# A change to a kernel

A Trainium2 kernel in Tile for eight cores. Each change is traced through the code before it is run; then its result is given, and at the end why.

## The inputs

From the reference program:

~~~python
D_MODEL = 1024
BATCH = 1
SEQ = 512
DEPTH = 1
CHUNK = 64
PLE_DIM = 256
EPS = 1e-6
D_SGU = 1024
SGU_BLOCK = 128
SGU_HEADS = 8
SGU_HEAD_DIM = D_SGU // SGU_HEADS
D_CONV = 1024
CONV_WIDTH = 31
D_POOL = 1024
POOL_WINDOWS = (2, 4, 8, 16)
POOL_GROUPS = len(POOL_WINDOWS)
POOL_GROUP_DIM = D_POOL // POOL_GROUPS
N_BRANCH = 3
D_IN = 2 * D_SGU + 2 * D_CONV + D_POOL + N_BRANCH * D_MODEL
SPLITS = (2 * D_SGU, 2 * D_SGU + 2 * D_CONV, 2 * D_SGU + 2 * D_CONV + D_POOL)
D_FF = -(-8 * D_MODEL // (3 * 256)) * 256
kernel_name = "hybrid_sgu_conformer_pool_block"
_drawn_inputs = setup_float32
def setup_float32(seed: int = 0) -> dict:
    key = jax.random.key(0)
    ks = jax.random.split(key, 32)
    f32 = jnp.float32
    def nrm(k, shape, scale):
        return jax.random.normal(k, shape, f32) * scale
    def gain(k, shape):
        return 1.0 + 0.05 * jax.random.normal(k, shape, f32)
    L = DEPTH
    return {
        "x": nrm(ks[0], (BATCH, SEQ, D_MODEL), 1.0),
        "p": nrm(ks[1], (DEPTH, BATCH, SEQ, PLE_DIM), 1.0),
        "g_mix_pre": gain(ks[2], (L, D_MODEL)),
        "w_in": nrm(ks[3], (L, D_MODEL, D_IN), D_MODEL ** -0.5),
        "w_sgu_s": nrm(ks[4], (L, SGU_HEADS, SGU_BLOCK, SGU_BLOCK), SGU_BLOCK ** -0.5),
        "b_sgu_s": 1.0 + 0.1 * jax.random.normal(ks[5], (L, SGU_HEADS, SGU_BLOCK), f32),
        "g_sgu_v": gain(ks[6], (L, D_SGU)),
        "b_sgu_v": nrm(ks[7], (L, D_SGU), 0.02),
        "w_sgu_out": nrm(ks[8], (L, D_SGU, D_MODEL), D_SGU ** -0.5),
        "w_dw": nrm(ks[9], (L, CONV_WIDTH, 1, D_CONV), CONV_WIDTH ** -0.5),
        "b_dw": nrm(ks[10], (L, D_CONV), 0.02),
        "g_conv_ln": gain(ks[11], (L, D_CONV)),
        "b_conv_ln": nrm(ks[12], (L, D_CONV), 0.02),
        "w_conv_out": nrm(ks[13], (L, D_CONV, D_MODEL), D_CONV ** -0.5),
        "w_pool": nrm(ks[14], (L, POOL_GROUPS, POOL_GROUP_DIM, POOL_GROUP_DIM), POOL_GROUP_DIM ** -0.5),
        "s_pool": 1.0 + 0.1 * jax.random.normal(ks[15], (L, D_POOL), f32),
        "w_pool_out": nrm(ks[16], (L, D_POOL, D_MODEL), D_POOL ** -0.5),
        "w_out": nrm(ks[17], (L, D_MODEL, D_MODEL), D_MODEL ** -0.5),
        "g_mix_post": gain(ks[18], (L, D_MODEL)),
        "g_ffn_pre": gain(ks[19], (L, D_MODEL)),
        "w_ffn_in": nrm(ks[20], (L, D_MODEL, 2 * D_FF), D_MODEL ** -0.5),
        "w_ffn_out": nrm(ks[21], (L, D_FF, D_MODEL), D_FF ** -0.5),
        "g_ffn_post": gain(ks[22], (L, D_MODEL)),
        "w_ple": nrm(ks[23], (L, PLE_DIM, D_MODEL), PLE_DIM ** -0.5),
        "w_ple_gate": nrm(ks[24], (L, D_MODEL, D_MODEL), D_MODEL ** -0.5),
    }
def setup_float32(seed=0):
    import zlib
    import numpy as np
    out = dict(_drawn_inputs(seed))
    spreads = {}
    factors = {'g_sgu_v': 3.367, 'b_sgu_v': 8.0, 'b_dw': 3.926, 'g_conv_ln': 2.706, 'b_conv_ln': 8.0}
    for name, (base, spread) in spreads.items():
        noise = np.random.default_rng([zlib.crc32(name.encode()), seed]).standard_normal(out[name].shape)
        drawn = base * np.exp(spread * noise) if base else spread * noise
        out[name] = __import__('jax').numpy.asarray(drawn.astype(out[name].dtype))
    for name, factor in factors.items():
        out[name] = (out[name] * factor).astype(out[name].dtype)
    return out
def setup_inputs():
    return {k: jnp.asarray(v).astype(jnp.bfloat16) for k, v in setup_float32(0).items()}
~~~

## The kernel

This version passes the check below. Parts that the changes do not touch are left out, as marked.

~~~python
import numpy as np
import ml_dtypes
from concourse import bass, mybir
BF = mybir.dt.bfloat16
F32 = mybir.dt.float32
I32 = mybir.dt.int32
A = mybir.AluOpType
AF = mybir.ActivationFunctionType
E = mybir.EngineType
X = mybir.AxisListType.X
S8 = ("core_a", "core_b", "hbm")
EPS = 1e-6
def input_shard_spec():
    return {
        "w_sgu_s": (None, S8, None, None),
        "b_sgu_s": (None, S8, None),
        "g_sgu_v": (None, S8),
        "b_sgu_v": (None, S8),
        "w_sgu_out": (None, None, ("core_a", "core_b")),
        "w_dw": (None, None, None, S8),
        "b_dw": (None, S8),
        "g_conv_ln": (None, S8),
        "b_conv_ln": (None, S8),
        "w_conv_out": (None, None, ("core_a", "core_b")),
        "w_pool": (None, ("core_a", "core_b"), None, "hbm"),
        "s_pool": (None, S8),
        "w_pool_out": (None, None, ("core_a", "core_b")),
        "w_ffn_out": (None, S8, None),
    }
def pool_tables():
    tab = np.zeros((8, 128, 3, 128), np.float32)
    j = np.arange(128)[:, None]
    i = np.arange(128)[None, :]
    for core in range(8):
        w = 2 ** (1 + core // 2)
        band = ((j <= i) & (j > i - w)).astype(np.float32)
        eye = (i == j).astype(np.float32)
        tab[core, :, 0] = band / np.minimum(i + 1, w) - eye
        tab[core, :, 1] = band / w - eye
        tab[core, :, 2] = (j - 128 > i - w).astype(np.float32) / w
    return tab
def kernel(tc, ins, outs):
    nc = tc.nc
    V, S, G, T, D = nc.vector, nc.scalar, nc.gpsimd, nc.tensor, nc.sync
    out = outs[0]
    groups = [list(range(8))]
    idx = np.arange(128)
    eye_d = nc.inline_tensor(np.eye(128, dtype=np.float32).astype(ml_dtypes.bfloat16), name="eye_d")
    m4_d = nc.inline_tensor(np.tile(np.eye(32, dtype=np.float32), (4, 1)).astype(ml_dtypes.bfloat16), name="m4_d")
    mask_d = nc.inline_tensor((idx[:, None] % 32 == idx[None, :] % 32).astype(np.float32), name="mask_d")
    sel_d = nc.inline_tensor((idx[:, None] == idx[None, :32]).astype(np.float32), name="sel_d")
    band_d = nc.inline_tensor(pool_tables().astype(ml_dtypes.bfloat16), name="band_d")
    with (
        tc.sbuf_pool(name="sb", bufs=1) as sb,
        tc.psum_pool(name="pm", bufs=6) as pm,
        tc.psum_pool(name="pt", bufs=2) as pt,
        tc.manual_schedule(engines={E.PE, E.Activation, E.DVE, E.Pool, E.SP}),
    ):
        shared = {"fs0": "win4", "fs1": "hsh", "wfo": "hnT", "fgT": "hg0", "h1T": "hg1", "fr0": "ut", "fr1": "vh", "fr2": "mx", "zg0": "mx", "zg1": "th", "z1": "zh", "fg0": "cb", "fg1": "csq",
                  "og20": "ut", "og0": "vh", "og21": "cbT", "og1": "w31", "zt": "xsq0", "zq": "xsq1", "vt": "tg", "pw": "xt2",
                  **{f"f{c}1{i}": f"f{c}0{i}" for c in "tg" for i in range(3)},
                  "bandr": "xt0", "ga": "w_conv_out", "ur": "xt3", "rB": "zh", "wple0": "xt0", "wple1": "xt1", "wpg7": "xt3",
                  **{f"wpg{i}": f"win{s}" for i, s in enumerate((2, 3, 1, 0, 5, 6, 7))}}
        def tile(shape, dt, name):
            return sb.tile(shape, dt, name=name, tag=shared.get(name, name))
        def bank(name):
            return pm.tile([128, 512], F32, name=name, tag="mm")
        def tbank(name):
            return pt.tile([128, 1024], BF, name=name, tag="tp")
        def sbank(name):
            return pt.tile([128, 512], F32, name=name, tag="tp")
        vst_all = tile([128, 8, 8], F32, "vst_all")
        cst_all = tile([128, 8, 8], F32, "cst_all")
        yc_all = tile([128, 8, 256], BF, "yc_all")
        ya_all = tile([128, 8, 256], BF, "ya_all")
        yb_all = tile([128, 8, 256], BF, "yb_all")
        mg_all = [tile([128, 8, 64], BF, f"mg_all{h}") for h in range(2)]
        hn_all = [tile([128, 8, 256], BF, f"hn_all{h}") for h in range(2)]
        f_all = [tile([128, 8, 256], BF, f"f_all{h}") for h in range(2)]
        r2_all = tile([128, 8, 32], F32, "r2_all")
        out_all = [tile([128, 8, 256], BF, f"out_all{h}") for h in range(2)]
        xt = [tile([128, 1024], BF, f"xt{t}") for t in range(4)]
        eye = tile([128, 128], BF, "eye")
        prm = tile([64, 128], BF, "prm")
        gpre = tile([8, 128], BF, "gpre")
        m4 = tile([128, 32], BF, "m4")
        xin = lambda t: ins["x"][0, t * 128:(t + 1) * 128, :]
        epsx = tile([128, 1], F32, "epsx")
        V.memset(epsx[:], EPS)
        scr = tile([128, 1], F32, "scr")
        G.memset(prm[:], 0.0)
        bcr = tile([128, 128], BF, "bcr")
        G.memset(bcr[:], 0.0)
        D.dma_start(out=xt[0][:], in_=xin(0))
        S.dma_start(out=eye[:], in_=eye_d[:, :])
        S.dma_start(out=xt[1][:], in_=xin(1))
        S.dma_start(out=gpre[:], in_=ins["g_mix_pre"][0].rearrange("(a b) -> a b", a=8))
        S.activation(scr[:], epsx[:], AF.Sqrt)
        S.dma_start(out=prm[0:31, :], in_=ins["w_dw"][0, :, 0, :])
        for r, k in ((31, "b_dw"), (32, "g_conv_ln"), (33, "b_conv_ln"), (34, "g_sgu_v"), (35, "b_sgu_v"),
# ... lines 101 to 106 left out
        def load_in(s):
            if s >= 4:
                win[s] = tile([128, 8, 256], BF, f"win{s}")
                D.dma_start(out=win[s][:], in_=w_in_v[:, :, bass.ds((pid // 2) * 256 + s * 1024, 256)])
            else:
                win[s] = tile([128, 8, 128], BF, f"win{s}")
                D.dma_start(out=win[s][:], in_=w_in_v[:, :, bass.ds(pid * 128 + s * 1024, 128)])
# ... lines 114 to 123 left out
        D.dma_start(out=bsB[:], in_=ins["b_sgu_s"][0].to_broadcast([128, 128]))
        mask = tile([128, 128], F32, "mask")
        D.dma_start(out=mask[:], in_=mask_d[:, :])
        sel = tile([128, 32], F32, "sel")
        D.dma_start(out=sel[:], in_=sel_d[:, :])
# ... lines 129 to 134 left out
        wbr, gq, big = {}, {}, {}
        xo = tile([128, 2, 256], BF, "xo")
        po = tile([32, 2, 256], BF, "po")
        FK = (128, 128, 96)
        def load(dst, src, after=None):
            d = D.dma_start(out=dst, in_=src)
            if after is not None:
                tc.add_manual_dep(d.ins, after.ins.name,
                                  mybir.DependencyInfo(mybir.DependencyClass.Sync, mybir.DependencyReason.DATA),
                                  reason="keep the queues free for the exchanges")
        def load_branch(k, after=None):
            wbr[k] = tile([128, 8, 256], BF, k)
            load(wbr[k][:], ins[k][0].rearrange("(j p) n -> p j n", p=128), after)
        def load_own(h, after=None):
            load(xo[:, h, :], ins["x"][0, bass.ds(pid * 64 + h * 32, 32), :].rearrange("t (q f) -> q t f", q=4), after)
        def load_p(h, after=None):
            load(po[:, h, :], ins["p"][0, 0, bass.ds(pid * 64 + h * 32, 32), :], after)
        g3r = tile([8, 128], BF, "g3r")
        g3T = tile([128, 8], F32, "g3T")
        def load_gain(k, after=None):
            gq[k] = tile([128, 256], BF, "q_" + k)
            load(gq[k][:], ins[k][0].rearrange("(q f) -> q f", q=4).unsqueeze(1).to_broadcast([4, 32, 256]), after)
        def load_wo(i, after=None):
            if i == 0:
                big["wo"] = tile([128, 8, 1024], BF, "wo")
            load(big["wo"][:, i * 2:(i + 1) * 2],
                 ins["w_out"][0, i * 256:(i + 1) * 256].rearrange("(j p) n -> p j n", p=128), after)
        def load_wfi(s, after=None):
            if s == 0:
                big["wfi"] = tile([128, 2, 8, 352], BF, "wfi")
            load(big["wfi"][:, s], ins["w_ffn_in"][0].rearrange("(j p) n -> p j n", p=128)
                 [:, :, bass.ds(pid * 352 + s * 2816, 352)], after)
        def load_wfo(after=None):
            big["wfo"] = tile([128, 3, 1024], BF, "wfo")
            load(big["wfo"][:, 0:2], ins["w_ffn_out"][0, 0:256].rearrange("(i p) n -> p i n", p=128), after)
            load(big["wfo"][0:96, 2], ins["w_ffn_out"][0, 256:352])
        epsq = tile([128, 4], F32, "epsq")
        for i, e in enumerate((EPS, 4 * EPS, EPS / 4, EPS)):
            V.memset(epsq[:, i:i + 1], e)
        ones = tile([128, 128], BF, "ones")
        V.memset(ones[:], 1.0)
# ... lines 176 to 188 left out
        def warm(n):
            b = sbank("warm")
            for _ in range(n):
                T.matmul(b[:, 0:128], ones[:], ones[:], start=True, stop=True)
        prmT = tile([128, 48], F32, "prmT")
        col = lambda o: prmT[:, o:o + 1]
# ... lines 195 to 198 left out
        diag = tile([128, 4, 128], BF, "diag")
        rB = tile([128, 512], BF, "rB")
        warm(20)
        def x_square(t):
            if t % 2:
                S.activation(xsq[0][:], xt[t][:], AF.Square, scale=1.0 / 32, accum_out=ssq[:, t:t + 1])
            else:
                V.scalar_tensor_tensor(xsq[1][:], xt[t][:], 1.0 / 1024, xt[t][:], A.mult, A.mult,
                                       accum_out=ssq[:, t:t + 1])
        def x_trans(xp, t):
            for i in (2, 0, 3, 1):
                for j in (2 * i, 2 * i + 1):
                    T.matmul(xp[i][:, (j % 2) * 256 + (t % 2) * 128:(j % 2) * 256 + (t % 2 + 1) * 128],
                             xt[t][:, j * 128:(j + 1) * 128], eye[:], start=True, stop=True)
        def x_evac_v(h, xp, i):
            V.tensor_tensor(hnT[:, 2 * i:2 * i + 2, h * 256:(h + 1) * 256], xp[i][:].rearrange("p (a b) -> p a b", a=2),
                            prmT[:, 40 + 2 * i:42 + 2 * i].unsqueeze(2).to_broadcast([128, 2, 256]), A.mult)
        def x_evac_s(h, xp, j):
            S.activation(hnT[:, j, h * 256:(h + 1) * 256], xp[j // 2][:, (j % 2) * 256:(j % 2 + 1) * 256], AF.Copy,
                         scale=col(40 + j))
        order = (4, 5, 0, 1, 6, 7, 2, 3)
        def proj(b, s, h, part=slice(8)):
            for j in order[part]:
                T.matmul(b, win[s][:, j, :], hnT[:, j, h * 256:(h + 1) * 256], start=j == order[0], stop=j == order[-1])
        sx = tile([128, 4], F32, "sx")
        def x_root(h):
            S.activation(sx[:, 2 * h:2 * h + 2], ssq[:, 2 * h:2 * h + 2], AF.Sqrt, bias=epsx[:, 0:1])
        def x_diag(h):
            hs = slice(2 * h, 2 * h + 2)
            V.reciprocal(rx[:, hs], sx[:, hs])
            V.tensor_tensor(diag[:, hs], eye[:].unsqueeze(1).to_broadcast([128, 2, 128]),
                            rx[:, hs].unsqueeze(2).to_broadcast([128, 2, 128]), A.mult)
        def x_spread(h):
            rb = sbank("rb")
            T.matmul(rb[:, 0:256], ones[:], diag[:, 2 * h:2 * h + 2].rearrange("p a b -> p (a b)"), start=True, stop=True)
            V.tensor_copy(rB[:, h * 256:(h + 1) * 256], rb[:, 0:256])
        x_square(0)
        xp = [bank(f"xp{i}") for i in range(4)]
# ... lines 237 to 256 left out
        x_trans(xq, 3)
        wcp = sbank("wcp")
        for g in range(4):
            T.matmul(wcp[:, g * 32:g * 32 + 31], w31[:, g].rearrange("k s c -> k (s c)"), eye[0:31, 0:31],
                     start=True, stop=True)
        for i in range(2):
            x_evac_v(1, xq, i)
# ... lines 264 to 276 left out
        x_root(1)
        S.activation(scr[:], sx[:, 3:4], AF.Gelu_apprx_tanh)
        proj(pag[1][:, 256:512], 2, 1)
        x_spread(0)
        proj(pag[0][:, 0:256], 3, 0)
        tg = tile([128, 512], F32, "tg")
        ga = tile([128, 2, 512], F32, "ga")
        def conv_scale(h):
            sl = slice(h * 256, (h + 1) * 256)
            V.tensor_tensor(ga[:, h].rearrange("p (a b) -> p a b", a=2), pag[h][:].rearrange("p (a b) -> p a b", a=2),
                            rB[:, sl].unsqueeze(1).to_broadcast([128, 2, 256]), A.mult)
        def conv_in(h):
            sl = slice(h * 256, (h + 1) * 256)
            S.activation(tg[:, sl], ga[:, h, 0:256], AF.Tanh, scale=0.5)
            V.scalar_tensor_tensor(hcp[:, 4 + h * 256:4 + (h + 1) * 256], tg[:, sl], 1.0, ga[:, h, 256:512],
                                   A.add, A.mult)
# ... lines 293 to 304 left out
        ) as cc:
            sems = list(cc.sems)
            def allgather(dst, src):
                sem = sems.pop(0)
                inc = cc.remote_dma_broadcast_einops(dst, src, remote_sem=sem, repeat="R p f -> S p R f")
                cc.wait_inc(sem, inc, acquire=[dst])
            def halves(name):
                t = tile([128, 4, 512], BF, name)
                return t, t[:, 0]
            def send_halves(dst, t, eng):
                eng(t[:, 3], t[:, 0])
                last = V.tensor_copy(t[:, 1:3], t[:, 0].unsqueeze(1).to_broadcast([128, 2, 512]))
                alltoall(dst, t[:].rearrange("p a (b f) -> p (a b) f", b=2))
                return last
            def chunk(v, h):
                return v.rearrange("p (a h k) -> p h a k", a=4, h=2)[:, h]
            def alltoall(dst, src):
                sem = sems.pop(0)
                inc = cc.remote_dma_broadcast_einops(dst, src, remote_sem=sem, rearrange="R p S f -> S p R f")
                cc.wait_inc(sem, inc, acquire=[dst])
            def newton(dst, var, n, name):
                a = tile([128, n], F32, name + "_a")
                return [
                    lambda: V.tensor_scalar(dst.bitcast(I32), var.bitcast(I32), -0.5, 0x5F3759DF, A.mult, A.add),
                    *(lambda: V.tensor_tensor(a[:], dst, dst, A.mult),
                      lambda: V.scalar_tensor_tensor(a[:], a[:], -0.5, var, A.mult, A.mult),
                      lambda: V.scalar_tensor_tensor(dst, a[:], 1.5, dst, A.add, A.mult)) * 2,
                ]
            def weave(a, b):
                for i in range(max(len(a), len(b))):
                    for steps in (a, b):
                        if i < len(steps):
                            steps[i]()
# ... lines 338 to 355 left out
            def v_proj(t):
                    i = t // 2
                    for j in range(8):
                        T.matmul(pv[i][:, (t % 2) * 128:(t % 2 + 1) * 128], hnT[:, j, t * 128:(t + 1) * 128],
                                 win[1][:, j, :], start=j == 0, stop=j == 7)
            def v_gelu(i):
                for t in (2 * i, 2 * i + 1):
                    S.activation(vt[:, t], pv[i][:, (t % 2) * 128:(t % 2 + 1) * 128], AF.Gelu_apprx_tanh,
                                 scale=rx[:, t:t + 1], accum_out=vs0[:, t:t + 1])
            def v_square():
                for t in range(4):
                    V.scalar_tensor_tensor(vsq[:], vt[:, t], 1.0, vt[:, t], A.mult, A.mult,
                                           accum_out=vs0[:, 4 + t:5 + t])
# ... lines 369 to 381 left out
            for g in range(4):
                rp = bank("rp")
                for s in range(4):
                    T.matmul(rp[s * 32:(s + 1) * 32, :], eye[:, g * 32:(g + 1) * 32], hcp[:, 4 - s:516 - s],
                             start=True, stop=True)
                (V.tensor_copy if g % 2 else S.copy)(hsh[:, g, 28:540], rp[:])
            v_proj(3)
            v_gelu(1)
            w1p = sbank("w1p")
            T.matmul(w1p[:, 0:128], ones[:], wT[:], start=True, stop=True)
            cst_s = tile([128, 128], F32, "cst_s")
            V.scalar_tensor_tensor(cst_s[:], w1p[:, 0:128], col(35), bsB[:], A.mult, A.add)
            v_square()
            i_vst = V.tensor_scalar(vst[:], vs0[:], 1.0 / 1024, None, A.mult)
# ... lines 396 to 400 left out
            load_branch("w_sgu_out")
            bandr = tile([128, 2, 4, 128], BF, "bandr")
            for t in range(4):
                for a, b in ((0, 0 if t == 0 else 1), (1, 2))[:1 if t == 3 else 2]:
                    S.mul(bandr[:, a, t], band[:, b], rx[:, t:t + 1])
            for t in (gcB, bcr):
                S.mul(t[:], t[:], 0.5)
# ... lines 408 to 412 left out
            cb = tile([128, 512], BF, "cb")
            V.tensor_scalar(cb[:], cp[:], col(31), None, A.add)
            csq = tile([128, 512], BF, "csq")
            S.activation(csq[:], cp[:], AF.Square, bias=col(31))
            zt = tile([128, 2, 512], BF, "zt")
            def z_proj(c):
                pz = bank("pz")
                for j in range(8):
                    T.matmul(pz[:], win[4][:, j, c * 128:(c + 1) * 128], hnT[:, j, :], start=j == 0, stop=j == 7)
                return pz
# ... lines 423 to 425 left out
            weave(vsteps, [])
            cstp = sbank("cstp")
            for t in range(4):
                T.matmul(cstp[:, t:t + 1], cb[:, t * 128:(t + 1) * 128], avg[:], start=True, stop=True)
                T.matmul(cstp[:, 4 + t:5 + t], csq[:, t * 128:(t + 1) * 128], avg[:], start=True, stop=True)
            cst = tile([128, 8], F32, "cst")
            i_cst = S.copy(cst[:], cstp[:, 0:8])
            allgather(cst_all[:], cst[:])
            S.copy(zt[:, 0], pz[:])
            load_branch("w_conv_out", i_cst)
            load_wo(0)
            load_wo(1)
# ... lines 438 to 446 left out
            def mix_prep():
                G.tensor_tensor(g12[:], gq["g_mix_post"][:], gq["g_ffn_pre"][:], A.mult)
                for h in range(2):
                    G.tensor_tensor(xg[:, h, :], xo[:, h, :], gq["g_ffn_pre"][:], A.mult)
            tp = tbank("tp")
            for t in range(4):
# ... lines 453 to 455 left out
            G.tensor_tensor(cbT[:].rearrange("p (a b) -> p a b", a=4), cbT[:].rearrange("p (a b) -> p a b", a=4),
                            gcB[:].unsqueeze(1).to_broadcast([128, 4, 128]), A.mult)
            ur = tile([128, 512], F32, "ur")
            ut = tile([128, 512], BF, "ut")
            def u_scale(h):
                sl = slice(h * 256, (h + 1) * 256)
                V.tensor_tensor(ur[:, sl], pu[h][:, 0:256], rB[:, sl], A.mult)
                S.activation(ut[:, sl], ur[:, sl], AF.Gelu_apprx_tanh)
            pu = [bank(f"pu{h}") for h in range(2)]
            for h in range(2):
# ... lines 466 to 468 left out
            for t in range(4):
                G.tensor_scalar(vh[:, t], vt[:, t], vrn[:, t:t + 1], vrn[:, 4 + t:5 + t], A.mult, A.add)
            weave(csteps, [])
            dgr = tile([128, 4, 128], BF, "dgr")
# ... lines 473 to 482 left out
            for t in range(4):
                T.matmul(mp[:, t * 128:(t + 1) * 128], vh[:, t], wT[:], start=True, stop=True)
            mx = tile([128, 512], BF, "mx")
            V.scalar_tensor_tensor(mx[:].rearrange("p (a b) -> p a b", a=4),
                                   mp[:].rearrange("p (a b) -> p a b", a=4), col(34),
                                   cst_s[:].unsqueeze(1).to_broadcast([128, 4, 128]), A.mult, A.add)
            ya4, ya = halves("ya4")
            V.tensor_tensor(ya, mx[:], ut[:], A.mult)
            i_ya = send_halves(ya_all[:], ya4, G.tensor_copy)
            gt = [tile([128, 512], F32, f"gt{b}") for b in range(3)]
            def gate_steps(b, h):
                pgt = bank("pgt")
                for m in range(2):
                    for j in range(8):
                        T.matmul(pgt[:, m * 128:(m + 1) * 128], win[5 + b][:, j, m * 128:(m + 1) * 128],
                                 chunk(hnO[:, j, :], h), start=j == 0, stop=j == 7)
                    yield
                S.activation(gt[b][:, h * 256:(h + 1) * 256], pgt[:, 0:256], AF.Tanh, scale=0.5)
                yield
            def gate_mm(b, h):
                g = gate_steps(b, h)
                next(g)
                next(g)
                return lambda: next(g)
            def gate(b, h):
                return gate_mm(b, h)()
            gates0 = [gate_mm(0, 0)]
# ... lines 510 to 515 left out
            for t in range(4):
                dst = lnp[t // 2][:, (t % 2) * 128:(t % 2 + 1) * 128]
                T.matmul(dst, bcr[:], ones[:], start=True, stop=False)
                T.matmul(dst, cbT[:, t * 128:(t + 1) * 128], dgr[:, t], start=False, stop=False)
                T.matmul(dst, gcB[:], dgn[:, t], start=False, stop=True)
            th = tile([128, 512], BF, "th")
            zq = tile([128, 4, 128], BF, "zq")
            yb4, yb = halves("yb4")
            for u in range(2):
                su = slice(u * 256, (u + 1) * 256)
                S.activation(th[:, su], lnp[u][:, 0:256], AF.Tanh)
                V.scalar_tensor_tensor(yb[:, su], th[:, su], 1.0, lnp[u][:, 0:256], A.add, A.mult)
            S.copy(zq[:].rearrange("p a b -> p (a b)"), pq[:])
            i_yb = send_halves(yb_all[:], yb4, G.tensor_copy)
            gates0.append(gate_mm(1, 0))
            pp = bank("pp")
            for t in range(4):
                T.matmul(pp[:, t * 128:(t + 1) * 128], zq[:, t], bandr[:, 0, t], start=True, stop=t == 0)
                if t:
                    T.matmul(pp[:, t * 128:(t + 1) * 128], zq[:, t - 1], bandr[:, 1, t - 1], start=False, stop=True)
            yc4, yc = halves("yc4")
            S.mul(yc, pp[:], col(36))
# ... lines 538 to 541 left out
            for f in gates0:
                f()
            gate(2, 0)
            mgl = []
            mgs = [tile([128, 8, 64], BF, f"mg{h}") for h in range(2)]
            for h in range(2):
                G.memset(mgs[h][:], 0.0)
            def merge(h):
# ... lines 550 to 554 left out
                def product(i, part):
                    w, y = (("w_sgu_out", ya_all), ("w_conv_out", yb_all), ("w_pool_out", yc_all))[i]
                    for r in range(8):
                        T.matmul(b[i][:, part * 128:(part + 1) * 128], wbr[w][:, r, part * 128:(part + 1) * 128],
                                 chunk(y[:, r, :], h), start=r == 0, stop=r == 7)
                def gate_sgu():
                    V.scalar_tensor_tensor(mc[:], gt[0][:, sl], 1.0, b[0][:, 0:256], A.add, A.mult)
                def gate_conv():
                    V.scalar_tensor_tensor(ma[:], gt[1][:, sl], 1.0, b[1][:, 0:256], A.add, A.mult)
                    V.tensor_tensor(ma[:], ma[:], mc[:], A.add)
                steps = [(product, 0, 0), (product, 0, 1), (product, 1, 0), (gate_sgu,), (product, 1, 1), (product, 2, 0)]
                for f, *a in steps + ([(product, 2, 1), (gate_conv,)] if h else [(gate_conv,), (product, 2, 1)]):
                    f(*a)
                    yield
                V.scalar_tensor_tensor(mc[:], gt[2][:, sl], 1.0, b[2][:, 0:256], A.add, A.mult)
                mgl.append(V.tensor_tensor(mg[:, bass.ds(own_slot, 4), :].rearrange("p a (m k) -> p m a k", m=2),
                                           ma[:].rearrange("p (m a k) -> p m a k", m=2, a=4),
                                           mc[:].rearrange("p (m a k) -> p m a k", m=2, a=4), A.add))
                alltoall(mg_all[h][:], mg[:])
                yield
            def square_sum(src, name):
                sq = tile([128, 256], BF, name + "_sq")
                ss = tile([128, 1], F32, name + "_ss")
                S.activation(sq[:], src, AF.Square, scale=1.0 / 32, accum_out=ss[:])
                return ss
            def rstd(ss, k, name, fast=True, beside=list):
                st = sbank(name + "_st")
                r = tile([128, 1], F32, name + "_r")
                if fast:
                    T.matmul(st[:, 0:1], mask[:], ss[:], start=True, stop=True)
                    S.activation(r[:], st[:, 0:1], AF.Sqrt, bias=epsq[:, k:k + 1])
                    V.reciprocal(r[:], r[:])
                else:
                    T.matmul(st[:, 0:1], mask[:], epsq[:, 2 + k:3 + k], start=True, stop=False)
                    T.matmul(st[:, 0:1], mask[:], ss[:], start=False, stop=True)
                    weave(newton(r[:], st[:, 0:1], 1, name), beside())
                return r[:, 0:1]
            def to_channels(src, name):
                tp = tbank("tp")
                for c in range(2):
                    T.transpose(tp[:, c * 128:(c + 1) * 128], src[:, c * 128:(c + 1) * 128], eye[:])
                dst = tile([128, 8, 32], BF, name)
                hsl.append(V.tensor_copy(dst[:].rearrange("p (q c) t -> p c q t", q=4),
                                         tp[:, 0:256].rearrange("p (c q t) -> p c q t", c=2, q=4)))
                return dst
            hsl, r2l = [], []
            h1 = [tile([128, 256], F32, f"h1{h}") for h in range(2)]
            def mix_out(h):
                op = bank("op")
                wo = big["wo"]
                mgm = tile([128, 4, 64], BF, f"mgm{h}")
                pairs = mg_all[h][:].rearrange("p (q t) f -> p q t f", t=2)
                V.tensor_tensor(mgm[:], pairs[:, :, 0], pairs[:, :, 1], A.add)
                for r in range(8):
                    for q in range(4):
                        T.matmul(op[q * 32:(q + 1) * 32, 0:256], mgm[:, r // 2, (r % 2) * 32:(r % 2 + 1) * 32], wo[:, r, q * 256:(q + 1) * 256],
                                 start=r == 0, stop=r == 7)
                ss = square_sum(op[:, 0:256], f"r1{h}")
                og2 = tile([128, 256], F32, f"og2{h}")
                og = tile([128, 256], F32, f"og{h}")
                def gained():
                    V.tensor_tensor(og2[:], op[:, 0:256], g12[:], A.mult)
                def gained_post():
                    V.tensor_tensor(og[:], op[:, 0:256], gq["g_mix_post"][:], A.mult)
                if h:
                    gained()
                    gained_post()
                yield
                if h == 0:
                    gained()
                r1 = rstd(ss, 1, f"r1{h}")
                hg = tile([128, 256], BF, f"hg{h}")
                def residual():
                    V.scalar_tensor_tensor(h1[h][:], og[:], r1, xo[:, h, :], A.mult, A.add)
                    return square_sum(h1[h][:], f"r2{h}")
                if h:
                    ss = residual()
                    V.scalar_tensor_tensor(og2[:], og2[:], r1, xg[:, h, :], A.mult, A.add)
                    yield
                    r2 = rstd(ss, 0, f"r2{h}")
                    S.activation(scr[:], r2, AF.Gelu_apprx_tanh)
                    V.tensor_scalar(hg[:], og2[:], r2, None, A.mult)
                else:
                    V.scalar_tensor_tensor(hg[:], og2[:], r1, xg[:, h, :], A.mult, A.add)
                yield
                hs = to_channels(hg, f"hs{h}")
                allgather(hn_all[h][:], hs[:].rearrange("p a b -> p (a b)"))
                yield
                if h:
                    return
                gained_post()
                ss = residual()
                yield
                r2 = rstd(ss, 0, f"r2{h}")
                yield
                rb = sbank(f"rb{h}")
                T.matmul(rb[:, 0:32], r2.to_broadcast([128, 128]), sel[:], start=True, stop=True)
                r2s = tile([128, 32], F32, f"r2s{h}")
                r2l.append(V.tensor_copy(r2s[:], rb[:, 0:32]))
                allgather(r2_all[:], r2s[:])
                yield
            at = [[tile([128, 256], BF, f"at{h}{i}") for i in range(3)] for h in range(2)]
            ffb = {}
            def ffn_mm(h, i, s, js=range(8)):
                n = FK[i]
                if js[0] == 0:
                    ffb[h, i, s] = bank("ffg" if s == 0 else "ffu")
                b = ffb[h, i, s]
                for j in js:
                    T.matmul(b[0:n, 0:256].rearrange("p (r t) -> p r t", r=8), big["wfi"][:, s, j, i * 128:i * 128 + n],
                             hn_all[h][:, :, j * 32:(j + 1) * 32], start=j == 0, stop=j == 7)
            fft = {}
            def ffn_gate(h, i):
                n = FK[i]
                ft = tile([128, 256], F32, f"ft{h}{i}")
                fg = tile([128, 256], F32, f"fg{h}{i}")
                fft[h, i] = ft, fg
                src = ffb[h, i, 0][0:n, 0:256]
                if h == 0:
                    fr = tile([128, 256], F32, f"fr{i}")
                    fft[h, i] = ft, fr
                    r2 = r2_all[0:n].rearrange("p r t -> p (r t)")
                    V.tensor_tensor(fg[0:n], src, r2, A.mult)
                    src = fg[0:n]
                S.activation(ft[0:n], src, AF.Tanh, scale=0.5)
                if h == 0:
                    (V if i == 2 else G).tensor_tensor(fr[0:n], fg[0:n], r2, A.mult)
            def ffn_act(h, i):
                n = FK[i]
                ft, fg = fft[h, i]
                gate = ffb[h, i, 0][0:n, 0:256] if h else fg[0:n]
                V.scalar_tensor_tensor(ft[0:n], ft[0:n], 1.0, gate, A.add, A.mult)
                V.tensor_tensor(at[h][i][0:n], ft[0:n], ffb[h, i, 1][0:n, 0:256], A.mult)
            def ffn_out(h):
                fs = tile([128, 8, 8, 32], BF, f"fs{h}")
                for m in range(0, 8, 2):
# ... lines 691 to 693 left out
                    for u in range(2):
                        dst = b[0][:, u * 256:(u + 1) * 256] if m < 6 else b[u][:, 0:256]
                        for i in range(3):
                            n = FK[i]
                            T.matmul(dst, big["wfo"][0:n, i, (m + u) * 128:(m + u + 1) * 128],
                                     at[h][i][0:n], start=i == 0, stop=i == 2)
                    if m < 6:
                        (S.copy if m else V.tensor_copy)(
                            fs[:, :, m:m + 2, :].rearrange("p s m t -> p m s t"),
                            b[0][:].rearrange("p (m s t) -> p m s t", m=2, s=8))
                    else:
                        for u in range(2):
                            S.copy(fs[:, :, m + u, :], b[u][:, 0:256].rearrange("p (s t) -> p s t", s=8))
                    if m == 6:
                        alltoall(f_all[h][:], fs[:].rearrange("p s m t -> p s (m t)"))
                    yield
            wple, wpg = [], []
            def load_wple(after):
                for k in range(2):
                    wple.append(tile([128, 1024], BF, f"wple{k}"))
                    load(wple[k][:], ins["w_ple"][0, k * 128:(k + 1) * 128], after)
            def load_wpg(js, after=None):
                for j in js:
                    wpg.append(tile([128, 1024], BF, f"wpg{j}"))
                    load(wpg[j][:], ins["w_ple_gate"][0, j * 128:(j + 1) * 128], after)
            pw = tile([128, 512], F32, "pw")
            def ple_p():
                pT = tile([128, 2, 2, 32], BF, "pT")
                tp = tbank("tp")
                for k in range(2):
                    for h in range(2):
                        T.transpose(tp[:, (k * 2 + h) * 32:(k * 2 + h + 1) * 32], po[:, h, k * 128:(k + 1) * 128],
                                    eye[0:32, 0:32])
                T.transpose(tp[:, 128:136], g3r[:], eye[0:8, 0:8])
                S.copy(pT[:].rearrange("p a b c -> p (a b c)"), tp[:, 0:128])
                S.copy(g3T[:], tp[:, 128:136])
                yield
                pwp = bank("pwp")
                for h in range(2):
                    for k in range(2):
                        for q in range(4):
                            T.matmul(pwp[q * 32:(q + 1) * 32, h * 256:(h + 1) * 256], pT[:, k, h, :],
                                     wple[k][:, q * 256:(q + 1) * 256], start=k == 0, stop=k == 1)
                yield
                S.mul(pw[:], pwp[:], 0.5)
                yield
            def tail(h):
                fp = bank("fp")
                for c in range(2):
                    for r in range(8):
                        for q in range(4):
                            m = q * 2 + c
                            T.matmul(fp[q * 32:(q + 1) * 32, c * 128:(c + 1) * 128],
                                     f_all[h][:, r, m * 32:(m + 1) * 32], eye[:], start=r == 0, stop=r == 7)
                ss = square_sum(fp[:, 0:256], f"r3{h}")
                fg = tile([128, 256], F32, f"fg{h}")
                V.tensor_tensor(fg[:], fp[:, 0:256], gq["g_ffn_post"][:], A.mult)
                yield
                r3 = rstd(ss, 1, f"r3{h}", fast=False)
                h2 = tile([128, 256], BF, f"h2{h}")
                V.scalar_tensor_tensor(h2[:], fg[:], r3, h1[h][:], A.mult, A.add)
                yield
                h2T = to_channels(h2, f"h2T{h}")
                yield
                zp = bank("zp")
                for j in range(8):
                    for q in range(4):
                        T.matmul(zp[q * 32:(q + 1) * 32, 0:256], h2T[:, j, :], wpg[j][:, q * 256:(q + 1) * 256],
                                 start=j == 0, stop=j == 7)
                zg = tile([128, 256], F32, f"zg{h}")
                S.activation(zg[:], zp[:, 0:256], AF.Tanh, scale=0.5)
                zb = tile([128, 256], BF, f"zb{h}")
                V.scalar_tensor_tensor(zb[:], zg[:], 1.0, pw[:, h * 256:(h + 1) * 256], A.add, A.mult)
                ot = tile([128, 256], BF, f"ot{h}")
                V.tensor_tensor(ot[:], zb[:], h2[:], A.add)
                allgather(out_all[h][:], ot[:])
                yield
            def tail_last(h):
                h1b = tile([128, 256], BF, "h1b")
                G.tensor_copy(h1b[:], h1[h][:])
                yield
                h1T = to_channels(h1b, "h1T")
                yield
                zh1 = bank("zh1")
                for j in range(8):
                    if j == 4:
                        yield
                    for q in range(4):
                        T.matmul(zh1[q * 32:(q + 1) * 32, 0:256], h1T[:, j, :], wpg[j][:, q * 256:(q + 1) * 256],
                                 start=j == 0, stop=j == 7)
                z1 = tile([128, 256], F32, "z1")
                S.copy(z1[:], zh1[:, 0:256])
                yield
                fT = [bank("fT0"), bank("fT1")]
                fgT = tile([128, 8, 32], BF, "fgT")
# ... lines 789 to 793 left out
                def scaled(u):
                    g3 = g3T[:, u * 4:(u + 1) * 4].unsqueeze(2).to_broadcast([128, 4, 32])
                    V.tensor_tensor(fgT[:, u * 4:(u + 1) * 4], f3[u], g3, A.mult)
                def squared(u):
                    S.activation(sqT[:, u * 4:(u + 1) * 4], f3[u], AF.Square, scale=1.0 / 32)
                scaled(0)
                squared(0)
# ... lines 801 to 805 left out
                def token_major(c):
                    for r in range(8):
                        for q in range(4):
                            m = q * 2 + c
                            T.matmul(fp[c][q * 32:(q + 1) * 32, 0:128], f_all[h][:, r, m * 32:(m + 1) * 32], eye[:],
                                     start=r == 0, stop=r == 7)
                def residual(c):
                    cs = slice(c * 128, (c + 1) * 128)
                    V.tensor_tensor(fg[:, cs], fp[c][:, 0:128], gq["g_ffn_post"][:, cs], A.mult)
                    V.scalar_tensor_tensor(h2[:, cs], fg[:, cs], r3[:, 0:1], h1[h][:, cs], A.mult, A.add)
                token_major(0)
                zp = bank("zp")
                st = sbank("r3_st")
                r3 = tile([128, 1], F32, "r3")
                for m in range(8):
                    for q in range(4):
                        T.matmul(st[q * 32:(q + 1) * 32, 0:1], sqT[:, m, :], ones[:, 0:1], start=m == 0, stop=m == 7)
                for j in range(8):
                    for q in range(4):
                        T.matmul(zp[q * 32:(q + 1) * 32, 0:256], fgT[:, j, :], wpg[j][:, q * 256:(q + 1) * 256],
                                 start=j == 0, stop=j == 7)
                S.activation(r3[:], st[:, 0:1], AF.Sqrt, bias=epsq[:, 1:2])
                V.reciprocal(r3[:], r3[:])
                S.activation(scr[:], r3[:], AF.Gelu_apprx_tanh)
                token_major(1)
                residual(0)
                zg = tile([128, 256], F32, f"zg{h}")
                V.scalar_tensor_tensor(zg[:], zp[:, 0:256], r3[:, 0:1], z1[:], A.mult, A.add)
                S.activation(zg[:], zg[:], AF.Tanh, scale=0.5)
                residual(1)
                zb = tile([128, 256], BF, f"zb{h}")
                V.scalar_tensor_tensor(zb[:], zg[:], 1.0, pw[:, h * 256:(h + 1) * 256], A.add, A.mult)
                ot = tile([128, 256], BF, f"ot{h}")
                V.tensor_tensor(ot[:], zb[:], h2[:], A.add)
                for i in range(4):
                    ps = slice(i * 32, (i + 1) * 32)
                    allgather(out_all[h][ps], ot[ps])
                yield
            def store(h):
                rows = out[0].rearrange("(r h t) f -> h t r f", r=8, h=2)[h]
                for q in range(4):
                    D.dma_start(
                        out=rows[:, :, q * 256:(q + 1) * 256], in_=out_all[h][q * 32:(q + 1) * 32])
            def run(*gens):
                for g in gens:
                    next(g, None)
            def finish(g):
                for _ in g:
                    pass
            m0, m1 = merge(0), merge(1)
            x0, x1 = mix_out(0), mix_out(1)
            o0, o1 = ffn_out(0), ffn_out(1)
            t0, t1 = tail(0), tail_last(1)
            run(m0, m0)
            g01 = gate_steps(0, 1)
            run(g01)
            finish(m0)
            finish(g01)
            gate(1, 1)
            gate(2, 1)
            S.activation(scr[:], gt[2][:, 511:512], AF.Sqrt, bias=epsx[:, 0:1], scale=0.0)
            p0 = ple_p()
            load_wfi(0, mgl[0])
            load_wple(None)
            run(m1, x0, m1, x0, m1, m1, m1, x0, m1, m1, m1, m1)
            load_wfi(1, mgl[1])
            run(p0, p0)
            finish(p0)
            load_gain("g_ffn_post")
            load_wfo()
            ffn_mm(0, 0, 0)
            run(x0, x1, x0)
            ffn_mm(0, 1, 0, range(4))
            run(x1)
            ffn_mm(0, 1, 0, range(4, 8))
            ffn_mm(0, 0, 1)
            run(x0, x1)
            ffn_mm(0, 1, 1)
            run(x1)
            ffn_gate(0, 0)
            ffn_gate(0, 1)
            ffn_mm(0, 2, 0)
            load_wpg(range(4), hsl[1])
            load_wpg(range(4, 8))
            ffn_gate(0, 2)
            ffn_act(0, 0)
            ffn_mm(0, 2, 1)
            ffn_act(0, 1)
            ffn_act(0, 2)
            ffn_mm(1, 0, 0)
            ffn_mm(1, 0, 1)
            ffn_gate(1, 0)
            finish(o0)
            ffn_act(1, 0)
            ffn_mm(1, 1, 0)
            ffn_gate(1, 1)
            ffn_mm(1, 1, 1)
            ffn_act(1, 1)
            run(t1, t1)
            ffn_mm(1, 2, 0)
            ffn_gate(1, 2)
            ffn_mm(1, 2, 1)
            ffn_act(1, 2)
            run(t0, o1, t0, o1, o1, o1, t0)
            run(t1, t0)
            S.activation(scr[:], scr[:], AF.Sqrt, bias=epsx[:, 0:1], scale=0.0)
            run(t1)
            store(0)
            finish(t1)
            store(1)
~~~

## The check

Each version is built for the chip and then run in the instruction-level simulator with its race detector on. The run must end, and the outputs must be finite and agree with the reference within bounds. A version can fail by a data race, a semaphore race, a deadlock, NaN or inf, wrong values, a read of memory that it has not written, or a refusal by the build. The simulator fills memory that was never written with NaN and refuses most reads of bytes that still belong to an earlier tile. Tile gives a tile its slot at its first write; tiles of one tag take their slots in the order in which the code first writes them, while other ready work may be reordered; a deadlock over slots is found when the kernel is built.

## Change 1, to the kernel above

~~~diff
--- before.py
+++ after.py
@@ -59,7 +59,7 @@
         shared = {"fs0": "win4", "fs1": "hsh", "wfo": "hnT", "fgT": "hg0", "h1T": "hg1", "fr0": "ut", "fr1": "vh", "fr2": "mx", "zg0": "mx", "zg1": "th", "z1": "zh", "fg0": "cb", "fg1": "csq",
                   "og20": "ut", "og0": "vh", "og21": "cbT", "og1": "w31", "zt": "xsq0", "zq": "xsq1", "vt": "tg", "pw": "xt2",
                   **{f"f{c}1{i}": f"f{c}0{i}" for c in "tg" for i in range(3)},
-                  "bandr": "xt0", "ga": "w_conv_out", "ur": "xt3", "rB": "zh", "wple0": "xt0", "wple1": "xt1", "wpg7": "xt3",
+                  "abj": "xsq1", "abj2": "zh", "bandr": "xt0", "ga": "w_conv_out", "ur": "xt3", "rB": "zh", "wple0": "xt0", "wple1": "xt1", "wpg7": "xt3",
                   **{f"wpg{i}": f"win{s}" for i, s in enumerate((2, 3, 1, 0, 5, 6, 7))}}
         def tile(shape, dt, name):
             return sb.tile(shape, dt, name=name, tag=shared.get(name, name))
@@ -599,6 +599,9 @@
                 return dst
             hsl, r2l = [], []
             h1 = [tile([128, 256], F32, f"h1{h}") for h in range(2)]
+            abc = tile([128, 3], F32, "abc")
+            abj = tile([128, 256], BF, "abj")
+            abj2 = tile([128, 256], BF, "abj2")
             def mix_out(h):
                 op = bank("op")
                 wo = big["wo"]
@@ -617,8 +620,11 @@
                 def gained_post():
                     V.tensor_tensor(og[:], op[:, 0:256], gq["g_mix_post"][:], A.mult)
                 if h:
+                    gained_post()
+                    V.scalar_tensor_tensor(abj[:], og[:], 2.0 / 1024, xo[:, h, :], A.mult, A.mult,
+                                           accum_out=abc[:, 1:2])
+                    S.activation(abj2[:], og[:], AF.Square, scale=1.0 / 32, accum_out=abc[:, 2:3])
                     gained()
-                    gained_post()
                 yield
                 if h == 0:
                     gained()
@@ -628,12 +634,20 @@
                     V.scalar_tensor_tensor(h1[h][:], og[:], r1, xo[:, h, :], A.mult, A.add)
                     return square_sum(h1[h][:], f"r2{h}")
                 if h:
-                    ss = residual()
+                    st = sbank("abc_st")
+                    T.matmul(st[:, 0:3], mask[:], abc[:], start=True, stop=True)
+                    ab = tile([128, 4], F32, "ab")
+                    V.tensor_copy(ab[:, 0:3], st[:, 0:3])
+                    V.scalar_tensor_tensor(ab[:, 3:4], ab[:, 2:3], r1, ab[:, 1:2], A.mult, A.add)
+                    V.scalar_tensor_tensor(ab[:, 3:4], ab[:, 3:4], r1, ab[:, 0:1], A.mult, A.add)
+                    V.tensor_scalar(ab[:, 3:4], ab[:, 3:4], 0.0, None, A.max)
+                    r2 = tile([128, 1], F32, f"r2{h}_r")
+                    S.activation(r2[:], ab[:, 3:4], AF.Sqrt, bias=epsq[:, 0:1])
                     V.scalar_tensor_tensor(og2[:], og2[:], r1, xg[:, h, :], A.mult, A.add)
-                    yield
-                    r2 = rstd(ss, 0, f"r2{h}")
-                    S.activation(scr[:], r2, AF.Gelu_apprx_tanh)
-                    V.tensor_scalar(hg[:], og2[:], r2, None, A.mult)
+                    V.reciprocal(r2[:], r2[:])
+                    S.activation(scr[:], r2[:], AF.Gelu_apprx_tanh)
+                    V.tensor_scalar(hg[:], og2[:], r2[:, 0:1], None, A.mult)
+                    V.scalar_tensor_tensor(h1[h][:], og[:], r1, xo[:, h, :], A.mult, A.add)
                 else:
                     V.scalar_tensor_tensor(hg[:], og2[:], r1, xg[:, h, :], A.mult, A.add)
                 yield
@@ -727,6 +741,7 @@
                 T.transpose(tp[:, 128:136], g3r[:], eye[0:8, 0:8])
                 S.copy(pT[:].rearrange("p a b c -> p (a b c)"), tp[:, 0:128])
                 S.copy(g3T[:], tp[:, 128:136])
+                S.activation(abj2[:], xo[:, 1, :], AF.Square, scale=1.0 / 32, accum_out=abc[:, 0:1])
                 yield
                 pwp = bank("pwp")
                 for h in range(2):
@@ -862,29 +877,31 @@
             finish(m0)
             finish(g01)
             gate(1, 1)
-            gate(2, 1)
-            S.activation(scr[:], gt[2][:, 511:512], AF.Sqrt, bias=epsx[:, 0:1], scale=0.0)
+            S.activation(scr[:], gt[1][:, 511:512], AF.Sqrt, bias=epsx[:, 0:1], scale=0.0)
             p0 = ple_p()
             load_wfi(0, mgl[0])
             load_wple(None)
-            run(m1, x0, m1, x0, m1, m1, m1, x0, m1, m1, m1, m1)
+            g21 = gate_steps(2, 1)
+            run(g21, x0, g21, x0, g21)
+            S.activation(scr[:], gt[2][:, 511:512], AF.Sqrt, bias=epsx[:, 0:1], scale=0.0)
+            run(m1, m1, x0, m1, m1, m1, m1, m1, m1, m1)
             load_wfi(1, mgl[1])
             run(p0, p0)
             finish(p0)
             load_gain("g_ffn_post")
             load_wfo()
             ffn_mm(0, 0, 0)
+            ffn_mm(0, 1, 0, range(4))
             run(x0, x1, x0)
-            ffn_mm(0, 1, 0, range(4))
+            ffn_mm(0, 1, 0, range(4, 8))
             run(x1)
-            ffn_mm(0, 1, 0, range(4, 8))
+            ffn_mm(0, 2, 0)
+            run(x0, x1)
             ffn_mm(0, 0, 1)
-            run(x0, x1)
+            run(x1)
             ffn_mm(0, 1, 1)
-            run(x1)
             ffn_gate(0, 0)
             ffn_gate(0, 1)
-            ffn_mm(0, 2, 0)
             load_wpg(range(4), hsl[1])
             load_wpg(range(4, 8))
             ffn_gate(0, 2)
~~~

### Trace

1. The hunks, in order.
 - `shared`: `abj` joins tag `xsq1` (with `zq`), `abj2` joins tag `zh` (with `rB`, `z1`).
 - New tiles: `abc` [128,3] F32, `abj` and `abj2` [128,256] BF.
 - `mix_out`, h=1, first stage: `gained_post` moves first; two reductions of `og` go into `abc` columns 1 and 2; `gained` follows.
 - `mix_out`, h=1, second stage: the square of `h1` and the second `rstd` go; one matmul of `abc` into a `tp` bank, a polynomial in `r1` in `ab`, a root and a reciprocal come in; one `yield` is removed; `h1[1]` is written last.
 - `ple_p`: a Square of `xo[:, 1, :]` into `abc[:, 0:1]`.
 - Driver: `gate(2, 1)` becomes the generator `g21` between steps of `x0`; the FFN products are reordered.

2. Does tag `xsq1` keep its order of first writes? `xsq[1]` is used by `x_square`. `zq` is written by `S.copy(zq...)` and last read by the `pp` products. `abj` is first written by vector in `x1`'s first stage, much later. Nothing printed reads `zq` after that. At 512 bytes it is smaller than `zq`'s 1024.

3. Tag `zh`: `rB` is read by `conv_scale` and `u_scale`. `abj2` is first written in `p0`'s first step, again in `x1`'s first stage, and is never read. `z1` is first written by `S.copy(z1[:], zh1[:, 0:256])` in `t1`, which is driven after both. So the order is `rB`, `abj2`, `z1`, and `z1`'s wait is on scalar instructions earlier in the same queue. No cycle arises there.

4. Is every column of `abc` written before `T.matmul(st[:, 0:3], mask[:], abc[:], ...)`? Column 0 comes from `p0`, whose first step is in `run(p0, p0)`, ahead of `run(x0, x1, x0)`. Column 1 is the vector `accum_out`, column 2 the scalar one, both in `x1`'s first stage. The matmul is in `x1`'s second stage, at the next `run(x1)`. All 128 partitions of all three columns are covered. Writers and reader are on different engines, and Tile generates those waits from the tile accesses. `xo[:, 1, :]` is a load already read by `mix_prep`; the call of `load_own` is in lines left out.

5. Do the values agree? `h1 = og*r1 + xo`, so the mean square is r1²·Σog²/1024 + r1·2Σog·xo/1024 + Σxo²/1024. Column 2 holds (og/32)², column 1 uses `2.0 / 1024`, column 0 holds (xo/32)². The lines form (c2·r1 + c1), then (that)·r1 + c0. The `mask` product sums the four partitions with equal index mod 32, the four 256-wide quarters of a token. `A.max` with 0 guards the root, and `epsq[:, 0:1]` is EPS, the constant that `rstd(ss, 0, ...)` used. The accumulators and product operands are F32; the bf16 `abj` and `abj2` are only thrown-away outputs. The algebra holds.

6. Are the new operands legal? `abc` and `mask` are both F32 in SBUF, and the output is 3 F32 columns of one PSUM bank. `V.tensor_copy(ab[:, 0:3], st[:, 0:3])` is vector reading one PSUM input. The `scalar_tensor_tensor` with `accum_out` takes two SBUF tensors starting at partition 0, so the Trainium skill's cross-quadrant hang of VectorE does not apply. Each in-place step on `ab[:, 3:4]` reads what vector just wrote. The same skill says its drain alone does not make that safe; Tile's semaphores carry the dependency, since the same tile is named.

7. Does removing the `yield` break the count of driver steps? `x1` now has: stage 1 (`op`, reductions), stage 2 (`r1` to `h1`), stage 3 (`to_channels`, `allgather`), then the return. The driver calls it in `run(x0, x1, x0)`, `run(x1)`, `run(x0, x1)`, `run(x1)`: 4 calls, the fourth returning through `next(g, None)`. `hsl[1]` is appended in the third, before `load_wpg(range(4), hsl[1])`. `x0` gets 2 + 1 steps, then steps 4, 5 and 6, as earlier.

8. Does `m1` still reach its exchange? The printed part of `merge` yields 8 times in the loop and once after `alltoall`: 9. The old list holds 9 `m1`; the new one is 2 + 7 = 9. `mgl[1]` exists for `load_wfi(1, mgl[1])`. Exchanges are popped as hn_all[0], mg_all[1], r2_all, hn_all[1], the old order, and the count is unchanged, so the semaphore list is used alike.

9. Is `gt[2]` ready? `g21` yields after m=0, after m=1, and after the Tanh; `run(g21, x0, g21, x0, g21)` gives three calls. The following dummy Sqrt reads column 511, written by that Tanh. `m1`'s use of `gt[2]` comes later. The earlier dummy now reads `gt[1]` column 511, written by `gate(1, 1)`. The m=0 group in `pgt` has stopped before m=1 starts, and `op` sits in another bank, so a start flag clears no open group.

10. Can the six `mm` banks run out? Writes in order: `pgt`, `op` (h=0), `m1`'s banks (allocation partly left out; `b[0..2]` are at most three at once), `pwp`, ffg0, ffg1, `op` (h=1), ffg2, ffu0, ffu1. `op` h=0 stays live until `gained_post` in `x0` step 4, which needs vector only and no later product. `m1` plus `op` plus `pgt` make at most five. Before ffn_gate the live set is ffg0, ffg1, ffg2, ffu0, ffu1: five, with `op` h=1 already read by its square and both gains. Even if slots rotated strictly, ffg1 would wait on `op` h=0, and that release does not depend on ffg1.

11. The two `tp` banks: `x0`'s `r20` statistic, `x1`'s `r11`, then `abc_st`, then `rb0`, then `h2`-side transposes. Each is read by vector or scalar before tensor needs the second one after it. `abc_st` needs `abc` only, and `r11` is read by the Sqrt, which needs neither. No wait points backwards.

12. `h1[1]` is now written after `hg`. Its reader is `G.tensor_copy(h1b[:], h1[h][:])` in `t1`, driven far later. `win7`, read by `g21`, is taken over by `wpg6` only from `load_wpg`, later in the code. Space shrinks: `r21_sq` (512 bytes) goes, `abc` and `ab` are a few words.

13. No fault was found. The riskiest access is the matmul reading `abc` columns written by two engines at three places; it is closed by `run(p0, p0)` standing before `run(x0, x1, x0)` and by Tile's waits. The version should run to the end with matching values; what remains open is in lines left out.

Verdict before the run: it passes the check (chance of passing: 88 in 100).

### Result

The version passed the check.

## Why change 1 passed

A near version deadlocked:

~~~text
concourse.bass_interp.DeadlockException: Deadlock detected!
Tile r20_sq_1063 (needed by I-1065, InstActivation from kernel.py::578) is waiting for a slot of tag 'r20_sq' (without tag= or offset=, a tile's tag is its name) of pool 'sb' (bufs=1); all of that tag's slots are held by abj2_768.
If the tiles on a line above must be live at the same time, raise bufs= for their tag or give some of them another tag.
Core 0, ins I-1103, InstActivation from kernel.py::578 deadlocked waiting for instruction I-1065, InstActivation from kernel.py::578 to start in instruction I-1103
[cut]
~~~

From that version to this one:

~~~diff
--- before.py
+++ after.py
@@ -60,5 +60,5 @@
                   "og20": "ut", "og0": "vh", "og21": "cbT", "og1": "w31", "zt": "xsq0", "zq": "xsq1", "vt": "tg", "pw": "xt2",
                   **{f"f{c}1{i}": f"f{c}0{i}" for c in "tg" for i in range(3)},
-                  "abj": "r10_sq", "abj2": "r20_sq", "bandr": "xt0", "ga": "w_conv_out", "ur": "xt3", "rB": "zh", "wple0": "xt0", "wple1": "xt1", "wpg7": "xt3",
+                  "abj": "xsq1", "abj2": "zh", "bandr": "xt0", "ga": "w_conv_out", "ur": "xt3", "rB": "zh", "wple0": "xt0", "wple1": "xt1", "wpg7": "xt3",
                   **{f"wpg{i}": f"win{s}" for i, s in enumerate((2, 3, 1, 0, 5, 6, 7))}}
         def tile(shape, dt, name):
~~~

The place most likely to break is the slot of `abj2`. It is written by `abj2[:], xo[:, 1, :]` in `ple_p`'s first step and again by `abj2[:], og[:]` in `x1`'s first stage, so its slot stays taken until the second write.

The line that keeps it right is `"abj2": "zh"`. In the printed lines the order on that tag is `rB` (last read in `u_scale`), both `abj2` writes, then `z1` in `t1`. No other owner of `zh` falls between the two writes.

The near version put `abj2` on `r20_sq`. `run(x0, x1, x0)` runs `x0`'s fourth step first, whose `residual` writes `r20_sq`, and only then `x1`'s first stage. So `r20_sq`, needed by I-1065, had to wait for a slot "held by abj2_768". The release needed an `abj2` write that stands later on the scalar queue, whose order `tc.manual_schedule` fixes. I-1103, from the same source line, waited for I-1065 to start; it is likely `x1`'s `square_sum` of `op`, just ahead of that write.

The rule comes from the code and the message: with bufs=1, a tag passes on only after its holder's last access. Tile found this while building, so no program reached a chip.

The trace in hindsight. The forecast was right. Step 3 decided it, ordering `rB`, `abj2`, `z1` on `zh` with both `abj2` writes ahead of `z1`. It did not show how the neighbouring choice fails.

Step 11 is false in "then `rb0`, then `h2`-side transposes": after `rb0`, the next `tp` bank is the one in `to_channels(hg, "hs1")`, at `x1`'s third call.

Step 12 names only one reader of `h1[1]`; `residual` in `tail_last` reads it too, later still in `t1`, so its conclusion stands.

The other counts hold: 4 calls of `x1`, 9 of `m1`, and five banks of `ffg0`, `ffg1`, `ffg2`, `ffu0`, `ffu1`.

Step 4 left the call of `load_own`, and step 10 the banks of `merge`, to left-out lines. The pass settles for the simulator that slots and banks suffice, that `abc` is written in time and that the values agree.

To carry over. When a scratch tile written at two places is given an existing tag with bufs=1, list every first write on that tag in driver order and check that no other tile of the tag comes between the two, above all on the same in-order engine.
